# A change to a kernel

A Trainium2 kernel in Tile for eight cores. Each change is traced through the code before it is run; then its result is given, and at the end why.

## The inputs

From the reference program:

~~~python
D_MODEL = 1024
BATCH = 1
SEQ = 256
DEPTH = 2
CHUNK = 64
EPS = 1e-6
N_BRANCHES = 2
D_CONV = D_MODEL
CONV_KERNEL = 31
D_POOL = D_MODEL
POOL_WINDOWS = (2, 4, 8, 16)
N_POOL_GROUPS = len(POOL_WINDOWS)
POOL_GROUP = D_POOL // N_POOL_GROUPS
D_IN = 2 * D_CONV + D_POOL + N_BRANCHES * D_MODEL
N_MOD = 6
PEER_HEADS = 8
PEER_NKEYS = 128
PEER_EXPERTS = PEER_NKEYS * PEER_NKEYS
PEER_DKEY = 256
PEER_DHALF = PEER_DKEY // 2
PEER_TOPK = 16
PEER_BLOCK = 128
kernel_name = "hybrid_gated_conv_pool_peer_encoder"
_drawn_inputs = setup_float32
def setup_float32(seed: int = 0) -> dict:
    key = jax.random.key(0)
    ks = jax.random.split(key, 24)
    f32 = jnp.float32
    L, D = DEPTH, D_MODEL
    nrm = lambda k, shape, s: jax.random.normal(k, shape, f32) * s
    return {
        "x": nrm(ks[0], (BATCH, SEQ, D), 1.0),
        "c": nrm(ks[1], (BATCH, D), 1.0),
        "ada_w": nrm(ks[2], (L, D, N_MOD * D), 0.5 * D ** -0.5),
        "ada_b": nrm(ks[3], (L, N_MOD * D), 0.02),
        "norm1_g": 1.0 + nrm(ks[4], (L, D), 0.05),
        "w_in": nrm(ks[5], (L, D, D_IN), D ** -0.5),
        "b_in": nrm(ks[6], (L, D_IN), 0.02),
        "conv_w": nrm(ks[7], (L, CONV_KERNEL, D_CONV), CONV_KERNEL ** -0.5),
        "conv_b": nrm(ks[8], (L, D_CONV), 0.02),
        "conv_ln_g": 1.0 + nrm(ks[9], (L, D_CONV), 0.05),
        "conv_ln_b": nrm(ks[10], (L, D_CONV), 0.02),
        "w_conv_out": nrm(ks[11], (L, D_CONV, D), D_CONV ** -0.5),
        "pool_w": nrm(ks[12], (L, N_POOL_GROUPS, POOL_GROUP, POOL_GROUP), POOL_GROUP ** -0.5),
        "pool_scale": 0.5 + nrm(ks[13], (L, D_POOL), 0.1),
        "w_out": nrm(ks[14], (L, D, D), D ** -0.5),
        "b_out": nrm(ks[15], (L, D), 0.02),
        "norm2_g": 1.0 + nrm(ks[16], (L, D), 0.05),
        "peer_wq": nrm(ks[17], (L, D, PEER_HEADS * PEER_DKEY), D ** -0.5),
        "peer_keys": nrm(ks[18], (L, PEER_HEADS, 2, PEER_NKEYS, PEER_DHALF), PEER_DHALF ** -0.5),
        "peer_u": nrm(ks[19], (L, PEER_EXPERTS, D), D ** -0.5),
        "peer_v": nrm(ks[20], (L, PEER_EXPERTS, D), 1.0),
        "final_g": 1.0 + nrm(ks[21], (D,), 0.05),
    }
def setup_float32(seed=0):
    import zlib
    import numpy as np
    out = dict(_drawn_inputs(seed))
    spreads = {}
    factors = {'b_in': 3.423, 'conv_b': 2.781, 'conv_ln_b': 3.377}
    for name, (base, spread) in spreads.items():
        noise = np.random.default_rng([zlib.crc32(name.encode()), seed]).standard_normal(out[name].shape)
        drawn = base * np.exp(spread * noise) if base else spread * noise
        out[name] = __import__('jax').numpy.asarray(drawn.astype(out[name].dtype))
    for name, factor in factors.items():
        out[name] = (out[name] * factor).astype(out[name].dtype)
    return out
def setup_inputs():
    return {k: jnp.asarray(v).astype(jnp.bfloat16) for k, v in setup_float32(0).items()}
~~~

## The kernel

This version passes the check below. Parts that the changes do not touch are left out, as marked.

~~~python
import numpy as np
import ml_dtypes
from concourse import mybir
import concourse.bass as bass
BF = mybir.dt.bfloat16
F32 = mybir.dt.float32
H16 = mybir.dt.float16
I32 = mybir.dt.int32
A = mybir.AluOpType
# ... lines 10 to 16 stand in the diff
NCELL = sum((a1 - a0) * nb for a0, a1, nb in CELLS)
def input_shard_spec():
    return {
        "ada_w": (None, None, C8),
        "ada_b": (None, C8),
        "conv_w": (None, None, C8),
# ... lines 23 to 26 left out
        "pool_w": (None, ("core_a", "core_b"), None, "hbm"),
# ... lines 28 to 42 left out
            out[g, t, t] -= 1.0
    return out.astype(ml_dtypes.bfloat16)
def kernel(tc, ins, outs):
    nc = tc.nc
# ... lines 47 to 53 stand in the diff
    iota = np.tile(np.arange(128), (128, 1))
    cmpc = np.zeros((128, 2, 16, 16), np.float32)
    cmpc[:, 0] = np.arange(16) * 16
    cmpc[:, 1] = np.arange(16)
# ... lines 58 to 69 left out
    idb_d = nc.inline_tensor(np.eye(128).astype(ml_dtypes.bfloat16), name="identb")
    from contextlib import ExitStack
    ET = mybir.EngineType
    with ExitStack() as es:
        cp = es.enter_context(tc.sbuf_pool(name="const", bufs=1))
        wp = es.enter_context(tc.sbuf_pool(name="w", bufs=1))
        ip = es.enter_context(tc.sbuf_pool(name="inter", bufs=1))
        pp = es.enter_context(tc.psum_pool(name="ps", bufs=1))
        es.enter_context(tc.manual_schedule(engines={ET.PE, ET.DVE, ET.Activation, ET.Pool, ET.SP}))
        def ps(tag, shape, dt=F32, bufs=2):
# ... lines 80 to 86 stand in the diff
                tot += n
                if tot > limit:
                    tc.add_manual_dep(i.ins, inst.ins.name, SYNC)
                    break
            flight.append((i, nbytes))
            return i
        W = [dict(), dict()]
        done = set()
        KB = 1024
        def load_ada(l):
            t = wp.tile([128, 8, 768], BF, name=f"ada{l}", tag="ada")
            for h in range(3):
                ld(
                    t[:, :, 256 * h : 256 * h + 256],
                    ins["ada_w"][l].rearrange("(k p) q -> p k q", p=128)[:, :, 256 * h : 256 * h + 256],
                    512 * KB,
                )
            W[l]["ada"] = t
        def load_win(l):
# ... lines 106 to 112 stand in the diff
            t = wp.tile([128, 8, 256], BF, name=f"wpp{l}", tag="wn", bufs=2)
            ld(t[:], src[:, :, 2, bass.ds((pid // 2) * 256, 256)], 512 * KB)
            W[l]["wpp"] = t
            t = wp.tile([128, 2, 128], BF, name=f"plw{l}", tag="plw", bufs=1)
            ld(t[:], ins["pool_w"][l, 0].rearrange("(h p) q -> p h q", p=128), 64 * KB)
# ... lines 118 to 124 stand in the diff
            ld(t[:], ins["peer_wq"][l].rearrange("(k p) q -> p k q", p=128), 512 * KB)
            W[l]["wq"] = t
            t = wp.tile([128, 2, 128], BF, name=f"keys{l}", tag="keys", bufs=1)
            ld(t[:], ins["peer_keys"][l, 0].rearrange("s n k -> n s k"), 64 * KB)
            W[l]["keys"] = t
        def load_u(l, i):
            t = wp.tile([128, 1024], BF, name=f"un{l}_{i}", tag="un", bufs=6)
            ld(t[:], ins["peer_u"][l, i * 128 : (i + 1) * 128, :], 256 * KB)
            W[l].setdefault("un", []).append(t)
        def load_v(l, i):
            t = wp.tile([128, 1024], BF, name=f"v{l}_{i}", tag="v", bufs=16)
            ld(t[:], ins["peer_v"][l, i * 128 : (i + 1) * 128, :], 256 * KB)
            W[l].setdefault("v", []).append(t)
        spq = []
        def later(fn, *need):
            spq.append((fn, need))
        def pump():
            while spq and all(n in done for n in spq[0][1]):
# ... lines 143 to 153 stand in the diff
        def rowload(w, name, ap, n, q=None):
            r = used[w]
# ... lines 156 to 195 stand in the diff
        later(lambda: load_sq(1, "wco", "w_conv_out"), "wo0")
        later(lambda: load_sq(1, "wo", "w_out"), "wo0")
        for i in range(16):
            later(lambda i=i: load_u(1, i), f"u0_{i + 10}" if i < 6 else f"u1_{i - 6}")
        for i in range(16):
            later(lambda i=i: load_v(1, i), "v0_1")
        idf = blob_t[:, 0:128].bitcast(F32)
# ... lines 203 to 208 stand in the diff
        class Chan:
            def __init__(self, l):
                R = self.R = {}
                p = "r_"
                if l == 0:
                    R["mg0"] = tile_i([128, 8, 6], F32, "mg0")
                    R["mg1"] = tile_i([128, 8, 6], F32, "mg1")
                    xa = tile_i([128, 2, 8, 128], H16, "xga")
# ... lines 217 to 225 left out
                R["sv"] = tile_i([128, 8, 256], H16, f"svg{l}", "svg")
# ... lines 227 to 245 left out
            def gather(self, n, src, pattern="R p f -> S p R f"):
                inc = self.cc.remote_dma_broadcast_einops(self.aps[n], src, remote_sem=self.sem[n], repeat=pattern)
                self.cc.wait_inc(self.sem[n], inc, acquire=[self.aps[n]])
                return self.aps[n]
            def a2a(self, n, src, pattern):
                inc = self.cc.remote_dma_broadcast_einops(self.aps[n], src, remote_sem=self.sem[n], rearrange=pattern)
                self.cc.wait_inc(self.sem[n], inc, acquire=[self.aps[n]])
                return self.aps[n]
        x0a = tile_i([128, 8, 128], H16, "x0a")
        x0b = tile_i([128, 8, 128], H16, "x0b")
        ch = Chan(0)
        ones = cp.tile([128, 1], BF, name="ones")
        V.memset(ones[:], 1.0 / 1024)
        cols = cp.tile([128, 128], F32, name="cols")
        colb = cp.tile([128, 128], F32, name="colb")
        def col(name, i, n=1):
            w, r = ro[name]
            return (cols if w == "a" else colb)[:, r + i : r + i + n]
        ct_p = ps("sm", [128, 8], BF)
# ... lines 265 to 270 stand in the diff
        V.tensor_mul(cact[:], ctb[:], csg[:])
        rowload("b", "n2", ins["norm2_g"].rearrange("l (k p) -> (l k) p", p=128), 16)
        rowload("b", "lg", ins["conv_ln_g"], 2)
        rowload("b", "lb", ins["conv_ln_b"], 2)
# ... lines 275 to 283 stand in the diff
            for j in js:
                V.tensor_scalar(W[l]["dg"][:, j, :], idb[:], col("cw", 31 * l + j), None, A.mult)
        ec = cp.tile([128, 16], F32, name="ec")
        V.memset(ec[:], float(np.e))
        mhalf = cp.tile([128, 2], F32, name="mhalf")
        V.memset(mhalf[:], -0.5)
        def rms(out, ssum):
            n = ssum.shape[-1]
            V.tensor_scalar(ssum, ssum, 0.0, EPS, A.max, A.add)
            G.tensor_tensor(out, ssum, mhalf[:, 0:n], A.pow)
        def rowbc(out_ps, colap):
            T.matmul(out_ps, colap.broadcast_to([128, 128]), idf, start=True, stop=True)
        def rowbc2(rt, tag="sm"):
            p = ps(tag, [128, 256])
# ... lines 298 to 309 stand in the diff
            else:
                V.tensor_copy(out, in_)
        def mod_send(l):
            ada = W[l]["ada"]
            mp = ps("sm", [128, 6])
            for i in range(6):
                for k in range(8):
                    T.matmul(
                        mp[:, i : i + 1],
                        ada[:, k, i * 128 : (i + 1) * 128],
                        cact[:, k : k + 1],
                        start=(k == 0),
                        stop=(k == 7),
                    )
            ml = tile_i([128, 6], F32, f"ml{l}")
            V.tensor_add(ml[:], mp[:], col("ada_b", 6 * l, 6))
            W[l]["m"] = ch.gather(f"mg{l}", ml[:]).rearrange("p r i -> p (r i)")
            done.add(f"mod{l}")
            pump()
        def mod_first(l):
            d, m = W[l], W[l]["m"]
            d["A1"] = tile_i([128, 8], F32, f"A1_{l}")
            V.scalar_tensor_tensor(d["A1"][:], m[:, 8:16], 1.0, col("n1", 8 * l, 8), A.add, A.mult)
            d["sh1"] = tile_i([128, 8], H16, f"sh1_{l}")
            V.tensor_copy(d["sh1"][:], m[:, 0:8])
        def mod_rest(l):
# ... lines 336 to 341 left out
            for nm, o in (("g1", 16), ("g2", 40)):
# ... lines 343 to 345 left out
                V.tensor_reduce(d[nm][:], tmp[:], axis=X, op=A.add)
            d["gb"] = tile_i([128, 1], F32, f"gb{l}")
            V.tensor_mul(d["gb"][:], d["g1"][:], col("bo", l))
        def bias_z(l, ns=(0, 1, 2, 3)):
            d = W[l]
            bp = ps("sm", [128, 4])
            if "bz" not in d:
                d["bz"] = tile_i([128, 4], F32, f"bz{l}")
            w, o = ro["b_in"]
            for n in ns:
                for k in range(8):
# ... lines 357 to 363 stand in the diff
                T.transpose(tp[:, k * 128 : (k + 1) * 128], src(k), idb[:])
            evac(eng, dst, tp[:])
        def pool_t(l, e0="a", e1="a"):
            d = W[l]
            d["wpt"] = wp.tile([128, 2, 1024], BF, name=f"wpt{l}", tag="wpt", bufs=1)
            for h, e in ((0, e0), (1, e1)):
                tr8(lambda k: d["wpp"][:, k, h * 128 : (h + 1) * 128], e, d["wpt"][:, h, :])
        def pool_w(l):
            d = W[l]
            d["wpool"] = wp.tile([128, 8, 128], H16, name=f"wpoolh{l}", tag="wpool", bufs=1)
            for q in range(2):
                wps = ps("tr", [128, 4, 128])
                for kk in range(4):
                    k = q * 4 + kk
                    for h in range(2):
                        T.matmul(
                            wps[:, kk, :],
                            d["wpt"][:, h, k * 128 : (k + 1) * 128],
                            d["plw"][:, h, :],
                            start=(h == 0),
                            stop=(h == 1),
                        )
                evac("a" if q else "v", d["wpool"][:, q * 4 : q * 4 + 4, :], wps[:])
            done.add(f"pool{l}")
            pump()
        def keys_t(l, e0="a", e1="v"):
            d = W[l]
            d["wqt"] = wp.tile([128, 2, 1024], BF, name=f"wqt{l}", tag="wpt", bufs=1)
            for h, e in ((0, e0), (1, e1)):
                tr8(lambda k: d["wq"][:, k, h * 128 : (h + 1) * 128], e, d["wqt"][:, h, :])
            kp = ps("tr", [128, 256], BF)
            for h in range(2):
# ... lines 396 to 405 stand in the diff
                    for h in range(2):
                        T.matmul(
                            mpp[:, kk, h * 128 : (h + 1) * 128],
                            d["wqt"][:, h, k * 128 : (k + 1) * 128],
                            d["kt"][:, h, :],
                            start=True,
                            stop=True,
                        )
                for kk in range(2):
                    k = 2 * q + kk
                    if kk:
# ... lines 417 to 422 stand in the diff
                    T.matmul(
                        qp[:, h : h + 1],
                        d["wq"][:, k, h * 128 : (h + 1) * 128],
                        d["sh2h"][:, k : k + 1],
                        start=(k == 0),
                        stop=(k == 7),
                    )
            qs = tile_i([128, 2], H16, f"qs{l}", "qs")
            V.tensor_copy(qs[:], qp[:])
            bp = ps("sm", [128, 256])
            for h in range(2):
                T.matmul(
                    bp[:, h * 128 : (h + 1) * 128],
                    qs[:, h : h + 1].broadcast_to([128, 128]),
                    d["kt"][:, h, :],
                    start=True,
# ... lines 439 to 445 stand in the diff
        def U(n, engs="av"):
            for j in range(n):
                l, i = uq_.pop(0)
                t = wp.tile([128, 8, 128], BF, name=f"ut{l}_{i}", tag="ut", bufs=16)
                un = W[l]["un"][i]
                tr8(lambda k: un[:, k * 128 : (k + 1) * 128], engs[j % len(engs)], t[:].rearrange("p k e -> p (k e)"))
                W[l].setdefault("ut", []).append(t)
                done.add(f"u{l}_{i}")
                pump()
        xr = tile_i([128, 256], F32, "xr")
        def sumsq(bs, n):
            sq = tile_i([128, 256], BF, f"sq{n}", "sq", 2)
            st = tile_i([128, 2], F32, f"st{n}", "st", 2)
            sp = ps("sm", [128, 2])
# ... lines 460 to 465 left out
        FILL = {}
        def fill(key):
            for f in FILL.get(key, ()):
                f()
        def scale_x(l, xg, bs):
            d = W[l]
            if "hA" not in d:
                d["hA"] = tile_i([128, 8, 256], H16, f"hA{l}", "hA")
            for k in range(8):
                o = d["hA"][:, k, :].rearrange("p (b t) -> p b t", b=2)
                for b in bs:
                    V.tensor_scalar(o[:, b], xg(b)[:, k, :], d["A1"][:, k : k + 1], None, A.mult)
        def z_mm(l, dst, ns, lo, hi):
            d = W[l]
            for k in range(8):
                for n in ns:
                    T.matmul(dst[n][:, lo:hi], d["win"][:, n, k, :], d["hA"][:, k, lo:hi], start=(k == 0), stop=(k == 7))
        def row_rms(l, rt):
            rb_p = rowbc2(rt)
# ... lines 485 to 511 stand in the diff
            sig(0)
# ... lines 513 to 521 stand in the diff
            sig(3)
            fill((l, "conv"))
            uc = tile_i([128, 256], H16, f"uc{l}", "uc")
            uq = tile_i([128, 256], BF, f"uq{l}", "sq", 2)
            V.tensor_scalar(uc[:], cv[:], col("cb", l), None, A.add)
            S.activation(uq[:], cv[:], F.Square, bias=col("cb", l))
            sp = ps("sm", [128, 4])
            for q, u in enumerate((uc, uq)):
                for b in range(2):
                    T.matmul(sp[:, 2 * q + b : 2 * q + b + 1], u[:, b * 128 : (b + 1) * 128], ones[:], start=True, stop=True)
# ... lines 532 to 552 left out
            sv = tile_i([128, 256], H16, f"svv{l}", "sx", 2)
            V.tensor_mul(sv[:], nf[:], nsg[:])
            svg = ch.gather("sv", sv[:])
            fill((l, "sv"))
            pt = tile_i([128, 2, 128], H16, f"pt{l}", "nsg")
            for b in range(2):
                zq = ps("mm", [128, 128])
                for k in range(8):
                    T.matmul(
                        zq[:], d["hA"][:, k, b * 128 : (b + 1) * 128], d["wpool"][:, k, :], start=(k == 0), stop=(k == 7)
                    )
                S.activation(pt[:, b, :], zq[:], F.Copy, scale=rt[:, b : b + 1])
            fill((l, "sv2"))
            po = ps("mm", [128, 256])
# ... lines 567 to 579 stand in the diff
            xa = tile_i([128, 256], F32, f"xa{l}", "f1", 2)
            V.tensor_scalar(xa[:], xr[:], d["gb"][:], None, A.add)
            fill((l, "y"))
            op = ps("mm", [128, 256])
            for k in range(8):
                T.matmul(op[:], d["wo"][:, k, :], yg[:, k, :], start=(k == 0), stop=(k == 7))
            done.add(f"wo{l}")
            xb = tile_i([128, 256], H16, f"xb{l}", "sx", 2)
            V.scalar_tensor_tensor(xb[:], op[:], d["g1"][:], xa[:], A.mult, A.add)
            d["xgb"] = ch.gather("xgb", xb[:])
            V.scalar_tensor_tensor(xr[:], op[:], d["g1"][:], xa[:], A.mult, A.add)
# ... lines 591 to 605 left out
        def topk_pairs(l, b, t16):
# ... lines 607 to 640 left out
            eq = tile_i([128, 2, 16, 16], BF, f"eq{l}{b}", "zz")
            V.tensor_tensor(
# ... lines 643 to 645 left out
                A.is_equal,
            )
            V.tensor_tensor(eq[:], eq[:], sif[:].unsqueeze(2).broadcast_to([128, 2, 16, 16]), A.mult)
            pl = tile_i([128, 3, 16], F32, f"pl{l}{b}", "pl", 2)
            V.tensor_reduce(
                pl[:, 0:2, :].rearrange("p h k -> p (h k)"), eq[:].rearrange("p h k a -> p (h k) a"), axis=X, op=A.add
            )
            return pl, ex
        def topk_send(l, b, plex):
            pl, ex = plex
            rz = tile_i([128, 1], F32, f"rz{l}{b}", "rz", 2)
            V.tensor_reduce(rz[:], ex[:], axis=X, op=A.add)
# ... lines 658 to 696 stand in the diff
            grv = gr.rearrange("p r (i q) -> p i r q", q=16)
            for c in cs:
                a = act[:, 4 * c : 4 * c + 4, b * 128 : (b + 1) * 128].rearrange("p i (r q) -> p i r q", q=16)
                V.tensor_tensor(a, a, grv[:, 4 * c : 4 * c + 4], A.mult)
        def v_mm(l, act, b, banks, rng):
            for i in rng:
                for n in range(2):
                    T.matmul(
                        banks[n],
                        act[:, i, b * 128 : (b + 1) * 128],
                        W[l]["v"][i][:, n * 512 : (n + 1) * 512],
# ... lines 708 to 717 left out
            xs = ps("sm", [128, 128])
# ... lines 719 to 722 left out
        def peer(l, tail):
            d = W[l]
            xg, sg = d["xgb"], d["sgb"]
            ss = tile_i([128, 2], F32, f"ssb{l}", "ssb")
            V.tensor_reduce(ss[:], sg.rearrange("p r b -> p b r"), axis=X, op=A.add)
            rt = tile_i([128, 2], F32, f"rtb{l}", "rtb")
            rms(rt[:], ss[:])
            def score(b):
                sp = ps("mm", [128, 256])
                for k in range(8):
                    T.matmul(sp[:], xg[:, k, b * 128 : (b + 1) * 128], d["wka"][:, k, :], start=(k == 0), stop=(k == 7))
                t = tile_i([128, 2, 128], F32, f"s{l}{b}", "s", 2)
                return sp, t
            def score_out(b, sp, t):
                V.scalar_tensor_tensor(
                    t[:].rearrange("p h n -> p (h n)"), sp[:], rt[:, b : b + 1], d["bs"][:], A.mult, A.add
                )
                return t
            s0 = score(0)
            rb_p = rowbc2(rt)
            rb = tile_i([128, 256], H16, f"rbb{l}", "rbb")
# ... lines 744 to 749 stand in the diff
                    h2[:, k : k + 2, :], xg[:, k : k + 2, :], rb[:].unsqueeze(1).broadcast_to([128, 2, 256]), A.mult
                )
            for k in range(4, 8):
                G.tensor_tensor(h2[:, k, :], xg[:, k, :], rb[:], A.mult)
            for k in range(8):
                S.activation(
                    h2[:, k, :], h2[:, k, :], F.Identity, scale=d["A2"][:, k : k + 1], bias=d["sh2"][:, k : k + 1]
                )
            s1 = score_out(1, *s1)
            act = tile_i([128, 16, 256], H16, f"act{l}", "act")
            fill((l, "u0"))
            vq = ps("vo", [128, 1024], bufs=1)
            first = [ps("mm", [128, 256])[:], ps("mm", [128, 256])[:], vq[:, 0:256], vq[:, 512:768]]
# ... lines 763 to 765 left out
            for e in range(4):
                S.activation(act[:, e, :], first[e], F.Gelu)
            def u_mm(rng):
                for i in rng:
                    ap = ps("mm", [128, 2, 256])
                    for e in range(2):
                        for k in range(8):
                            T.matmul(ap[:, e, :], d["ut"][2 * i + e][:, k, :], h2[:, k, :], start=(k == 0), stop=(k == 7))
                    S.activation(act[:, 2 * i : 2 * i + 2, :], ap[:], F.Gelu)
            t0 = topk_keys(l, 0, s0)
            p0 = topk_pairs(l, 0, t0)
# ... lines 777 to 794 stand in the diff
            bk0 = [vo[:, 0:512], vo[:, 512:1024]]
            v_mm(l, act, 0, bk0, range(16))
            gate(act, 1, gr1)
            fill((l, "va"))
            or0 = out_send(l, 0, bk0)
            bk1 = [ps("mm", [128, 512])[:], ps("mm", [128, 512])[:]]
            v_mm(l, act, 1, bk1, range(0, 8))
            fill((l, "vb"))
            out_sum(l, 0, or0)
            tail(0)
# ... lines 805 to 846 stand in the diff
        def tail0(b):
            bsl = slice(b * 128, (b + 1) * 128)
            xb = tile_i([128, 128], H16, f"xba{b}", "xba", 2)
            V.tensor_copy(xb[:], xr[:, bsl])
            ch.gather(f"xga{b}", xb[:])
            st = sumsq((b,), f"a{b}")
            st_a[b] = ch.gather(f"sga{b}", st)
            if b == 0:
                scale_x(1, lambda b: xga[:, b], (0,))
        def z_half():
# ... lines 857 to 884 stand in the diff
            V.tensor_scalar(xf[:], xr[:, bsl], col("fg", 0), None, A.mult)
            st = sumsq((b,), f"f{b}")
            tp = ps("sm", [128, 128], BF)
            T.transpose(tp[:], xf[:], idb[:])
# ... lines 889 to 891 left out
            sg = ch.gather(f"sgf{b}", st)
            if b:
                finish(0)
            st_a[b] = (xo, sg)
            if b:
                finish(1)
        def finish(b):
            xo, sg = st_a[b]
            ss = tile_i([128, 1], F32, f"ssf{b}")
            V.tensor_reduce(ss[:], sg.rearrange("p r b -> p b r"), axis=X, op=A.add)
            rt = tile_i([128, 1], F32, f"rtf{b}")
# ... lines 903 to 908 left out
~~~

## The check

Each version is built for the chip and then run in the instruction-level simulator with its race detector on. The run must end, and the outputs must be finite and agree with the reference within bounds. A version can fail by a data race, a semaphore race, a deadlock, NaN or inf, wrong values, a read of memory that it has not written, or a refusal by the build. The simulator fills memory that was never written with NaN and refuses most reads of bytes that still belong to an earlier tile. Tile gives a tile its slot at its first write; tiles of one tag take their slots in the order in which the code first writes them, while other ready work may be reordered; a deadlock over slots is found when the kernel is built. The race detector takes semaphore waits and drains, with what follows from them, as order. Queue order serves between TensorE's matmuls and transposes, except in the row-tile case below; on another engine it does not order a compute instruction's write after an earlier compute instruction's read, whatever the distance. It also counts as data races, when nothing orders them, two engines on one PSUM bank and 32-partition quadrant, reads included; two matmuls from different row tiles of one tiling mode into one bank and quadrant; and two Pool instructions in which different Q7 cores both read or both write the same 16 partitions, the cores being counted from each operand's start partition. A wait on an engine's compute instruction covers its earlier compute instructions. Most reads of SBUF or PSUM bytes last written under another tensor's name are refused, padding included.

## Change 1, to the kernel above

~~~diff
--- before.py
+++ after.py
@@ -10,7 +10,6 @@
 F = mybir.ActivationFunctionType
 X = mybir.AxisListType.X
 RG = [list(range(8))]
-INFLIGHT = 1024 * 1024
 C8 = ("core_a", "core_b", "hbm")
 EPS = 1e-6
 CELLS = ((0, 2, 16), (2, 4, 5), (4, 16, 3))
@@ -47,7 +46,6 @@
     ins = {k: v[tuple(slice(None) for _ in v.shape)] for k, v in ins.items()}
     V, G, S, T = nc.vector, nc.gpsimd, nc.scalar, nc.tensor
     dma = nc.sync.dma_start
-    pid = nc.sync.partition_id()
     band_d = nc.inline_tensor(_bands(), name="bands")
     oh_d = nc.inline_tensor(np.eye(8, dtype=np.float32), name="onehots")
     code = [a * 16 + b for a0, a1, nb in CELLS for a in range(a0, a1) for b in range(nb)]
@@ -80,7 +78,9 @@
             return pp.tile(shape, dt, name=tag, tag=tag, bufs=bufs)
         SYNC = mybir.DependencyInfo(mybir.DependencyClass.Sync, mybir.DependencyReason.SCHED_ONLY)
         flight = []
-        def ld(dst, src, nbytes, limit=INFLIGHT):
+        lim = [2048 * 1024]
+        def ld(dst, src, nbytes):
+            limit = lim[0]
             i = dma(dst, src)
             tot = nbytes
             for inst, n in reversed(flight):
@@ -106,7 +106,9 @@
             t = wp.tile([128, 4, 8, 128], BF, name=f"win{l}", tag="win")
             src = ins["w_in"][l].rearrange("(k p) (j q) -> p k j q", p=128, q=1024)
             for n, j in enumerate((1, 0, 3, 4)):
-                ld(t[:, n], src[:, :, j, bass.ds(pid * 128, 128)], 512 * KB)
+                for h in range(2):
+                    hs = slice(4 * h, 4 * h + 4)
+                    ld(t[:, n, hs], src[:, hs, j, bass.ds(pid * 128, 128)], 256 * KB)
             W[l]["win"] = t
         def load_wpp(l):
             src = ins["w_in"][l].rearrange("(k p) (j q) -> p k j q", p=128, q=1024)
@@ -118,7 +120,9 @@
             W[l]["plw"] = t
         def load_sq(l, nm, key):
             t = wp.tile([128, 8, 128], BF, name=f"{nm}{l}", tag=nm, bufs=1)
-            ld(t[:], ins[key][l].rearrange("(k p) q -> p k q", p=128), 512 * KB)
+            for h in range(2):
+                hs = slice(4 * h, 4 * h + 4)
+                ld(t[:, hs], ins[key][l].rearrange("(k p) q -> p k q", p=128)[:, hs], 256 * KB)
             W[l][nm] = t
         def load_wq(l):
             t = wp.tile([128, 8, 256], BF, name=f"wq{l}", tag="wn", bufs=2)
@@ -143,11 +147,11 @@
                 spq.pop(0)[0]()
         cin = cp.tile([8, 128], BF, name="cin")
         dma(cin[:], ins["c"][0].rearrange("(k p) -> k p", p=128))
-        idb = cp.tile([128, 128], BF, name="idb")
-        S.dma_start(idb[:], idb_d[:])
         ra = cp.tile([128, 128], BF, name="ra")
         rb_ = cp.tile([128, 128], BF, name="rb_")
+        dmy = cp.tile([128, 1], F32, name="dmy")
         V.memset(ra[:], 0.0)
+        V.memset(dmy[:], 0.0)
         V.memset(rb_[:], 0.0)
         ro = {}
         used = {"a": 0, "b": 0}
@@ -156,40 +160,50 @@
             ro.setdefault(name, (w, r))
             (q or S.dma_start)((ra if w == "a" else rb_)[r : r + n, :], ap)
             used[w] = r + n
+        def table(f):
+            S.activation(dmy[:], dmy[:], f)
+        rowload("a", "cw", ins["conv_w"].rearrange("l k c -> (l k) c"), 62)
+        idb = cp.tile([128, 128], BF, name="idb")
+        S.dma_start(idb[:], idb_d[:])
         load_ada(0)
         rowload("a", "ada_b", ins["ada_b"].rearrange("l (i q) -> (l i) q", q=128), 12)
-        rowload("a", "cw", ins["conv_w"].rearrange("l k c -> (l k) c"), 62)
         rowload("a", "n1", ins["norm1_g"].rearrange("l (k p) -> (l k) p", p=128), 16)
         rowload("a", "cb", ins["conv_b"], 2)
-        for l in range(2):
-            rowload(
-                "a", "b_in", ins["b_in"][l].rearrange("(j q) -> j q", q=1024)[:, bass.ds(pid * 128, 128)], 5, q=dma
-            )
-        oh = cp.tile([128, 8], F32, name="oh")
-        xin = cp.tile([128, 2, 128], BF, name="xin")
-        dma(xin[:], ins["x"][0].rearrange("(b p) d -> p b d", p=128)[:, :, bass.ds(pid * 128, 128)])
-        dma(oh[:], oh_d[bass.ds(pid, 1), :].broadcast_to([128, 8]))
+        table(F.Sigmoid)
         xnat = []
         for b in range(2):
             t = wp.tile([128, 1024], BF, name=f"xnat{b}", tag="v", bufs=16)
             ld(t[:], ins["x"][0, b * 128 : (b + 1) * 128, :], 256 * KB)
             xnat.append(t)
+        pid = nc.sync.partition_id()
         load_win(0)
+        for l in range(2):
+            rowload(
+                "b", "b_in", ins["b_in"][l].rearrange("(j q) -> j q", q=1024)[:, bass.ds(pid * 128, 128)], 5, q=dma
+            )
         blob_t = cp.tile([128, blob.shape[1]], I32, name="blob")
         ld(blob_t[:], blob_d[:], 400 * KB)
         load_wpp(0)
-        for i in range(6):
+        oh = cp.tile([128, 8], F32, name="oh")
+        xin = cp.tile([128, 2, 128], BF, name="xin")
+        dma(xin[:], ins["x"][0].rearrange("(b p) d -> p b d", p=128)[:, :, bass.ds(pid * 128, 128)])
+        dma(oh[:], oh_d[bass.ds(pid, 1), :].broadcast_to([128, 8]))
+        load_wq(0)
+        for i in range(4):
             load_u(0, i)
+        lim[0] = 1024 * KB
         band = cp.tile([128, 2, 256], BF, name="band")
         ld(band[:], band_d[bass.ds(pid // 2, 1)].rearrange("o (h p) t -> p (o h) t", p=128), 128 * KB)
         load_sq(0, "wco", "w_conv_out")
+        load_u(0, 4)
+        load_u(0, 5)
         load_sq(0, "wo", "w_out")
-        load_wq(0)
-        later(lambda: load_ada(1), "mod0")
         for i in range(6, 16):
             later(lambda i=i: load_u(0, i), f"u0_{i - 6}")
+        later(lambda: load_ada(1), "mod0")
         for i in range(16):
             later(lambda i=i: load_v(0, i), "mod0")
+        later(lambda: lim.__setitem__(0, 512 * KB))
         later(lambda: load_win(1), "z0")
         later(lambda: load_wpp(1), "pool0")
         later(lambda: load_wq(1), "keys0")
@@ -203,6 +217,7 @@
         iot = blob_t[:, 128:384]
         cmpt = blob_t[:, 384:640].bitcast(BF)
         iob = blob_t[:, 640:704].bitcast(BF)
+        iota8 = cp.tile([128, 128, 8], BF, name="iota8")
         codes = blob_t[:, 704 : 704 + NCELL]
         def tile_i(shape, dt, name, tag=None, bufs=1):
             return ip.tile(shape, dt, name=name, tag=tag or name, bufs=bufs)
@@ -265,6 +280,9 @@
         T.transpose(ct_p[:], cin[:], idb[:8, :8])
         ctb = cp.tile([128, 8], F32, name="ctb")
         V.tensor_copy(ctb[:], ct_p[:])
+        cols_p = ps("sm", [128, 128], BF)
+        T.transpose(cols_p[:], ra[:], idb[:])
+        V.tensor_copy(cols[:], cols_p[:])
         csg = cp.tile([128, 8], F32, name="csg")
         S.activation(csg[:], ctb[:], F.Sigmoid)
         cact = cp.tile([128, 8], H16, name="cact")
@@ -275,9 +293,6 @@
         rowload("b", "psc", ins["pool_scale"], 2)
         rowload("b", "bo", ins["b_out"], 2)
         rowload("b", "fg", ins["final_g"].unsqueeze(0), 1)
-        cols_p = ps("sm", [128, 128], BF)
-        T.transpose(cols_p[:], ra[:], idb[:])
-        V.tensor_copy(cols[:], cols_p[:])
         def diag(l, js):
             if "dg" not in W[l]:
                 W[l]["dg"] = wp.tile([128, 31, 128], BF, name=f"dg{l}", tag="dg", bufs=1)
@@ -298,12 +313,10 @@
             for b in range(2):
                 rowbc(p[:, b * 128 : (b + 1) * 128], rt[:, b : b + 1])
             return p
-        wrm = cp.tile([128, 512], BF, name="wrm")
-        G.memset(wrm[:], 0.0)
         def warm(n):
             t = ps("tr", [128, 512])
             for _ in range(n):
-                T.matmul(t[:], idb[:], wrm[:], start=True, stop=True)
+                T.matmul(t[:], idb[:], cmpt, start=True, stop=True)
         def evac(eng, out, in_):
             if eng == "a":
                 S.activation(out, in_, F.Copy)
@@ -357,7 +370,7 @@
                     T.matmul(bp[:, n : n + 1], d["win"][:, n, k, :], d["sh1"][:, k : k + 1], start=(k == 0), stop=(k == 7))
             for n in ns:
                 c = o + 5 * l + (1, 0, 3, 4)[n]
-                V.tensor_add(d["bz"][:, n : n + 1], bp[:, n : n + 1], cols[:, c : c + 1])
+                V.tensor_add(d["bz"][:, n : n + 1], bp[:, n : n + 1], colb[:, c : c + 1])
         def tr8(src, eng, dst):
             tp = ps("tr", [128, 1024], BF)
             for k in range(8):
@@ -396,10 +409,11 @@
                 T.transpose(kp[:, h * 128 : (h + 1) * 128], d["keys"][:, h, :], idb[:])
             d["kt"] = wp.tile([128, 2, 128], BF, name=f"kt{l}", tag="kt", bufs=1)
             V.tensor_copy(d["kt"][:].rearrange("p h n -> p (h n)"), kp[:])
-        def keys_w(l):
+        def keys_w(l, qs):
             d = W[l]
-            d["wka"] = wp.tile([128, 8, 256], H16, name=f"wka{l}", tag="wka", bufs=1)
-            for q in range(4):
+            if "wka" not in d:
+                d["wka"] = wp.tile([128, 8, 256], H16, name=f"wka{l}", tag="wka", bufs=1)
+            for q in qs:
                 mpp = ps("tr", [128, 2, 256])
                 for kk in range(2):
                     k = 2 * q + kk
@@ -417,6 +431,8 @@
                         V.tensor_scalar(d["wka"][:, k, :], mpp[:, kk], d["A2"][:, k : k + 1], None, A.mult)
                     else:
                         S.activation(d["wka"][:, k, :], mpp[:, kk], F.Copy, scale=d["A2"][:, k : k + 1])
+        def keys_b(l):
+            d = W[l]
             qp = ps("sm", [128, 2])
             for h in range(2):
                 for k in range(8):
@@ -439,7 +455,7 @@
                     stop=True,
                 )
             d["bs"] = tile_i([128, 256], F32, f"bs{l}", "bs")
-            V.tensor_copy(d["bs"][:], bp[:])
+            S.activation(d["bs"][:], bp[:], F.Copy)
             done.add(f"keys{l}")
             pump()
         uq_ = [(l, i) for l in range(2) for i in range(16)]
@@ -485,27 +501,22 @@
             rb = tile_i([128, 256], F32, f"rb{l}", "rb")
             S.activation(rb[:], rb_p[:], F.Copy)
             return rb
-        def mixer(l, rt, zv, zlo, rb):
+        def mixer(l, rt, zv, zlo):
             d = W[l]
             dst = {0: zv[:, 0:256], 1: zv[:, 512:768]}
             z_mm(l, dst, (0, 1), zlo, 256)
             if l == 0:
                 bias_z(0, (0, 1))
-            if rb is None:
-                rb = row_rms(l, rt)
+            rb = row_rms(l, rt)
             dst[2] = ps("mm", [128, 256])
             dst[3] = ps("mm", [128, 256])
             z_mm(l, dst, (2, 3), 0, 256)
-            if l == 0:
-                bias_z(0, (2, 3))
-            done.add(f"z{l}")
-            pump()
             zz = tile_i([128, 4, 256], H16, f"zz{l}", "zz")
-            sg = tile_i([128, 4, 256], H16, f"sgm{l}", "sgm")
+            sg = tile_i([128, 3, 256], H16, f"sgm{l}", "sgm")
             def zev(n):
                 V.tensor_tensor(zz[:, n, :], dst[n], rb[:], A.mult)
             def sig(n):
-                S.activation(sg[:, n, :], zz[:, n, :], F.Sigmoid, bias=d["bz"][:, n : n + 1])
+                S.activation(sg[:, max(n - 1, 0), :], zz[:, n, :], F.Sigmoid, bias=d["bz"][:, n : n + 1])
             up = tile_i([128, 286], H16, f"up{l}", "up")
             G.memset(up[:, 0:30], 0.0)
             zev(0)
@@ -513,9 +524,13 @@
             zev(1)
             V.scalar_tensor_tensor(up[:, 30:286], zz[:, 1, :], d["bz"][:, 1:2], sg[:, 0, :], A.add, A.mult)
             fill((l, "preconv"))
-            cv = ps("mm", [128, 256])
+            cv = ps("sm", [128, 256])
             for j in range(31):
                 T.matmul(cv[:], d["dg"][:, j, :], up[:, j : j + 256], start=(j == 0), stop=(j == 30))
+            if l == 0:
+                bias_z(0, (2, 3))
+            done.add(f"z{l}")
+            pump()
             zev(2)
             zev(3)
             sig(2)
@@ -567,13 +582,13 @@
             for b in range(2):
                 T.matmul(po[:], pt[:, b, :], band[:, b, :], start=(b == 0), stop=(b == 1))
             yp = tile_i([128, 256], H16, f"yp{l}", "yp")
-            V.scalar_tensor_tensor(yp[:], po[:], col("psc", l), sg[:, 3, :], A.mult, A.mult)
+            V.scalar_tensor_tensor(yp[:], po[:], col("psc", l), sg[:, 2, :], A.mult, A.mult)
             fill((l, "sv3"))
             cp_ = ps("mm", [128, 256])
             for k in range(8):
                 T.matmul(cp_[:], d["wco"][:, k, :], svg[:, k, :], start=(k == 0), stop=(k == 7))
             y = tile_i([128, 256], H16, f"y{l}", "nf")
-            V.tensor_mul(y[:], cp_[:], sg[:, 2, :])
+            V.tensor_mul(y[:], cp_[:], sg[:, 1, :])
             yb = tile_i([128, 256], H16, f"yb{l}", "sx", 2)
             V.tensor_add(yb[:], y[:], yp[:])
             yg = ch.gather("y", yb[:])
@@ -658,39 +673,36 @@
             V.reciprocal(rz[:], rz[:])
             V.tensor_scalar(pl[:, 2, :], ex[:], rz[:], None, A.mult)
             return ch.a2a(f"pr{b}", pl[:], "R (S q) j k -> S q j R k")
-        def oh_head(l, b, pr, oog):
-            kp = ps("sm", [128, 3, 16])
-            for j in range(3):
-                T.transpose(kp[:, j, :], pr[:, j].rearrange("q r k -> q (r k)"), idf[:16, :16])
-            ksb = tile_i([128, 16], BF, f"ksb{l}{b}", "ksb", 2)
-            V.tensor_copy(ksb[:], kp[:, 1, :])
-            ks = tile_i([128, 3, 16], F32, f"ks{l}{b}", "ks", 2)
-            V.tensor_copy(ks[:], kp[:])
-            kn = tile_i([128, 3, 16], F32, f"kn{l}{b}", "kn", 2)
-            V.tensor_scalar(kn[:], ks[:], -1.0, None, A.mult)
-            V.tensor_tensor(
-                oog[:, 1],
-                iob.unsqueeze(1).broadcast_to([128, 16, 128]),
-                ksb[:].unsqueeze(2).broadcast_to([128, 16, 128]),
-                A.is_equal,
-            )
-            return ks, kn
-        def oh_tail(l, b, kk, oog, nv=10):
-            ks, kn = kk
-            o1 = oog[:, 0]
-            for q in range(16):
-                if q < nv:
-                    V.tensor_scalar(o1[:, q, :], iob, ks[:, 0, q : q + 1], ks[:, 2, q : q + 1], A.is_equal, A.mult)
-                else:
-                    t = tile_i([128, 128], F32, f"sqd{l}{b}{q}", "sqd", 2)
-                    S.activation(t[:], iob, F.Square, bias=kn[:, 0, q : q + 1])
-                    S.activation(o1[:, q, :], t[:], F.Relu, bias=ks[:, 2, q : q + 1], scale=kn[:, 2, q : q + 1])
-        def g_mm(l, b, oog, engs="aaaa"):
-            gs = oog[:, 2].rearrange("p a c -> p (a c)").rearrange("p (i q) -> p i q", q=16)
+        def oh_views(oog):
+            return [oog[:, j].rearrange("p a c -> p (a c)").rearrange("p (n q) -> p n q", q=16) for j in range(3)]
+        def onehots(l, b, pr, oog, js):
+            key = f"ks{b}"
+            if key not in W[l]:
+                kp = ps("sm", [128, 3, 16])
+                for j in range(3):
+                    T.transpose(kp[:, j, :], pr[:, j].rearrange("q r k -> q (r k)"), idf[:16, :16])
+                ks = tile_i([128, 3, 16], H16, f"ks{l}{b}", "ks", 2)
+                V.tensor_copy(ks[:], kp[:])
+                W[l][key] = ks
+            ks = W[l][key]
+            o = oh_views(oog)
+            for j in js:
+                for h in range(2):
+                    hs = slice(8 * h, 8 * h + 8)
+                    V.tensor_tensor(
+                        o[j][:, :, hs],
+                        iota8[:],
+                        ks[:, j, hs].unsqueeze(1).broadcast_to([128, 128, 8]),
+                        A.is_equal,
+                    )
+                if j == 0:
+                    V.tensor_tensor(o[0], o[0], ks[:, 2, :].unsqueeze(1).broadcast_to([128, 128, 16]), A.mult)
+        def g_mm(l, b, oog, engs="avav"):
+            o1, o2, gs = oh_views(oog)
             for w in range(4):
                 gp = ps("tr", [128, 4, 128])
                 for q in range(4):
-                    T.matmul(gp[:, q, :], oog[:, 1, 4 * w + q, :], oog[:, 0, 4 * w + q, :], start=True, stop=True)
+                    T.matmul(gp[:, q, :], o2[:, :, 4 * w + q], o1[:, :, 4 * w + q], start=True, stop=True)
                 evac(engs[w], gs[:, :, 4 * w : 4 * w + 4].rearrange("p i q -> p q i"), gp[:])
             return ch.a2a(f"gr{b}", gs.rearrange("p (s i) q -> p s (i q)", s=8), "R p S f -> S p R f")
         def gate(act, b, gr, cs=range(4)):
@@ -744,6 +756,7 @@
             S.activation(rb[:], rb_p[:], F.Copy)
             s1 = score(1)
             s0 = score_out(0, *s0)
+            table(F.Gelu)
             h2 = tile_i([128, 8, 256], H16, f"h2{l}", "hA")
             for k in (0, 2):
                 V.tensor_tensor(
@@ -777,18 +790,19 @@
             t1 = topk_keys(l, 1, s1)
             pr0 = topk_send(l, 0, p0)
             p1 = topk_pairs(l, 1, t1)
-            u_mm(range(2, 5))
+            for i in (2, 3, 4):
+                fill((l, f"u{i}"))
+                u_mm([i])
             oog = wp.tile([128, 3, 16, 128], H16, name=f"oog{l}", tag="ada")
-            kk0 = oh_head(l, 0, pr0, oog)
+            onehots(l, 0, pr0, oog, (1,))
             pr1 = topk_send(l, 1, p1)
-            u_mm(range(5, 6))
-            oh_tail(l, 0, kk0, oog)
-            u_mm(range(6, 8))
-            fill((l, "u"))
+            onehots(l, 0, pr0, oog, (0,))
+            for i in (5, 6, 7):
+                fill((l, f"u{i}"))
+                u_mm([i])
             gr0 = g_mm(l, 0, oog)
-            kk1 = oh_head(l, 1, pr1, oog)
-            oh_tail(l, 1, kk1, oog)
             fill((l, "g"))
+            onehots(l, 1, pr1, oog, (1, 0))
             gr1 = g_mm(l, 1, oog)
             gate(act, 0, gr0)
             vo = ps("vo", [128, 1024], bufs=1)
@@ -805,42 +819,44 @@
             v_mm(l, act, 1, bk1, range(8, 16))
             done.add(f"v{l}_1")
             pump()
+            table(F.Sigmoid)
             or1 = out_send(l, 1, bk1)
             fill((l, "or"))
             out_sum(l, 1, or1)
             tail(1)
-        x_p = ps("tr", [128, 256], BF)
+        diag(0, range(14))
+        mod_send(0)
+        ssx = tile_i([128, 2], F32, "ssx")
+        sqx = tile_i([128, 1024], BF, "sqx", "zz")
         for b in range(2):
-            T.transpose(x_p[:, b * 128 : (b + 1) * 128], xin[:, b, :], idb[:])
-        warm(8)
-        mod_send(0)
-        V.tensor_copy(xr[:], x_p[:])
-        ssx = tile_i([128, 2], F32, "ssx")
-        sqx = tile_i([128, 1024], BF, "sqx", "sgm")
-        for b in range(2):
-            tr8(lambda k: xnat[b][:, k * 128 : (k + 1) * 128], "v", (x0a, x0b)[b][:].rearrange("p k t -> p (k t)"))
+            tr8(lambda k: xnat[b][:, k * 128 : (k + 1) * 128], "va"[b], (x0a, x0b)[b][:].rearrange("p k t -> p (k t)"))
             S.activation(sqx[:], xnat[b][:], F.Square, scale=1.0 / 32, accum_out=ssx[:, b : b + 1])
+        rt0 = tile_i([128, 2], F32, "rt0")
+        diag(0, range(14, 24))
+        mod_first(0)
+        scale_x(0, lambda b: (x0a, x0b)[b][:], (0, 1))
+        rms(rt0[:], ssx[:])
         cb_p = ps("sm", [128, 128], BF)
         T.transpose(cb_p[:], rb_[:], idb[:])
         V.tensor_copy(colb[:], cb_p[:])
-        rt0 = tile_i([128, 2], F32, "rt0")
-        rms(rt0[:], ssx[:])
-        rb0 = row_rms(0, rt0)
-        diag(0, range(16))
-        warm(8)
-        mod_first(0)
-        scale_x(0, lambda b: (x0a, x0b)[b][:], (0, 1))
-        FILL[(0, "preconv")] = [lambda: diag(0, range(16, 31)), lambda: U(1, "a")]
+        G.tensor_copy(iota8[:], iob.unsqueeze(2).broadcast_to([128, 128, 8]))
+        def residual():
+            x_p = ps("tr", [128, 256], BF)
+            for b in range(2):
+                T.transpose(x_p[:, b * 128 : (b + 1) * 128], xin[:, b, :], idb[:])
+            V.tensor_copy(xr[:], x_p[:])
+        FILL[(0, "preconv")] = [lambda: diag(0, range(24, 31))]
         FILL[(0, "conv")] = [lambda: mod_rest(0)]
-        FILL[(0, "ln")] = [lambda: U(1, "a"), lambda: pool_t(0, "a", "v"), lambda: warm(2)]
-        FILL[(0, "sv")] = [lambda: pool_w(0)]
-        FILL[(0, "sv2")] = [lambda: U(1)]
-        FILL[(0, "sv3")] = [lambda: U(1, "v")]
-        FILL[(0, "y")] = [lambda: keys_t(0), lambda: U(1), lambda: keys_w(0)]
-        FILL[(0, "xb")] = [lambda: mod_send(1), lambda: U(4)]
+        FILL[(0, "ln")] = [lambda: pool_t(0, "a", "v"), lambda: U(1, "a")]
+        FILL[(0, "sv")] = [lambda: pool_w(0), residual]
+        FILL[(0, "sv2")] = [lambda: keys_t(0, "a", "v")]
+        FILL[(0, "sv3")] = [lambda: U(1, "a")]
+        FILL[(0, "y")] = [lambda: keys_w(0, range(4)), lambda: U(1), lambda: keys_b(0)]
+        FILL[(0, "xb")] = [lambda: U(3)]
         zv = ps("vo", [128, 1024], bufs=1)
-        mixer(0, rt0[:], zv, 0, rb0)
-        U(7)
+        mixer(0, rt0, zv, 0)
+        for i in (2, 3, 4, 5, 6):
+            FILL[(0, f"u{i}")] = [lambda: U(2, "a")]
         rta = tile_i([128, 2], F32, "rta")
         st_a = {}
         zn = {}
@@ -857,28 +873,29 @@
             zn["zv"] = ps("vo", [128, 1024], bufs=1)
             z_mm(1, {0: zn["zv"][:, 0:256], 1: zn["zv"][:, 512:768]}, (0, 1), 0, 128)
         xga = ch.xga
-        FILL[(0, "g")] = [lambda: U(4, "a")]
+        FILL[(0, "u4")].append(lambda: mod_send(1))
+        FILL[(0, "g")] = [lambda: U(3, "a")]
         FILL[(0, "va")] = [lambda: diag(1, range(16))]
         FILL[(0, "vb")] = [lambda: mod_first(1), lambda: mod_rest(1), lambda: diag(1, range(16, 31))]
-        FILL[(0, "or")] = [z_half, lambda: bias_z(1), lambda: pool_t(1, "a", "a"), lambda: pool_w(1)]
+        FILL[(0, "or")] = [z_half, lambda: bias_z(1), lambda: pool_t(1, "a", "a")]
         peer(0, tail0)
         ch.close()
         ch = Chan(1)
-        warm(3)
+        pool_w(1)
+        ssa = tile_i([128, 2], F32, "ssa")
         scale_x(1, lambda b: xga[:, b], (1,))
-        ssa = tile_i([128, 2], F32, "ssa")
         for b in range(2):
             V.tensor_reduce(ssa[:, b : b + 1], st_a[b].rearrange("p r b -> p b r"), axis=X, op=A.add)
         rms(rta[:], ssa[:])
-        FILL[(1, "preconv")] = [lambda: U(1, "a")]
-        FILL[(1, "ln")] = [lambda: U(2, "a"), lambda: warm(3)]
+        FILL[(1, "ln")] = [lambda: U(1, "a"), lambda: keys_t(1, "a", "v")]
         FILL[(1, "sv")] = [lambda: U(1)]
         FILL[(1, "sv2")] = [lambda: U(1)]
-        FILL[(1, "sv3")] = [lambda: U(1, "v"), lambda: warm(2)]
-        FILL[(1, "y")] = [lambda: keys_t(1), lambda: U(1), lambda: keys_w(1)]
-        FILL[(1, "xb")] = [lambda: U(4)]
-        mixer(1, rta[:], zn["zv"], 128, None)
-        U(1)
+        FILL[(1, "sv3")] = [lambda: keys_w(1, (0,)), lambda: U(1, "a")]
+        FILL[(1, "y")] = [lambda: keys_w(1, (1, 2, 3)), lambda: U(1, "a"), lambda: keys_b(1)]
+        FILL[(1, "xb")] = [lambda: U(2)]
+        mixer(1, rta, zn["zv"], 128)
+        for i in (2, 3, 4):
+            FILL[(1, f"u{i}")] = [lambda: U(2, "a")]
         def tail1(b):
             bsl = slice(b * 128, (b + 1) * 128)
             xf = tile_i([128, 128], BF, f"xf{b}", "xf", 2)
~~~

### Trace

1. Hunks in order.
   - `INFLIGHT` goes. `lim` becomes a mutable limit read in `ld`.
   - `pid` moves below the first loads.
   - `load_win` and `load_sq` load in halves.
   - `cw` moves to the first rows of `ra`, and `b_in` moves to `rb_`. `dmy` and `table` are new.
   - `wq0` loads earlier. `ada1` loads after the `u0` loads.
   - `iota8` is new in `const`, and `wrm` goes.
   - `cols_p` is transposed earlier. `bias_z` reads `colb`.
   - `keys_w(l, qs)` and `keys_b` split the old function. `bs` is evacuated by ACT.
   - `mixer`: `rb` is always computed inside, `sg` has 3 planes, `cv` moves to tag `sm`, and `bias_z(0,(2,3))` follows the convolution.
   - `onehots` and `oh_views` replace `oh_head` and `oh_tail`. `g_mm` reads strided views.
   - `peer` fills `u2` to `u7`.
   - The prologue and most `FILL` lists are rearranged. `sqx` moves to tag `zz`, and `mod_send(1)` moves to `u4`.

2. Load limit. `limit = lim[0]` is 2 MB, then 1 MB, then 512 KB. At 512 KB a 512 KB load exceeds the limit at the newest flight entry and gets a Sync edge from it. Every such edge points from an older DMA of the same queue to a newer one, so no cycle forms. The `later(lambda: lim.__setitem__...)` entry has an empty `need`, and `all()` of nothing is true, so it pops.

3. Is `pid` read before it is set? `load_ada(0)` and the `xnat` loads do not use it. `load_win(0)` is the first printed user and follows the assignment. Lines 58 to 69 are left out; no printed line shows a use there. The half loads are `t[:, n, hs]` = [128,4,128] against `src[:, hs, j, ...]` = [128,4,128], covering k 0-3 and 4-7.

4. Row tables. `ra` holds `cw` 0-61, `ada_b` 62-73, `n1` 74-89 and `cb` 90-91. All are issued before the `ra` transpose, and `V.memset(ra[:], 0.0)` fills the rest. `rb_` has `b_in` at 0-4 and 5-9, so `o` = 0 and `c = 5*l + (1,0,3,4)[n]` hits the right rows. The later `b` rows follow from 10. `colb` is written before `mixer(0,...)`, its first reader. `mod_send`, `mod_first` and `diag` read `cols`, which is ready by then. This closes.

5. `dmy` is zeroed by V before any `table` call. Its in-place ACT results (sigmoid, gelu) are finite and feed nothing.

6. U counts, layer 0, against `W[1]["ada"]`. `mod_send(1)` needs `load_ada(1)` already traced, and the FIFO puts that behind `load_u(0,15)`, which needs `u0_9`. Could the key be missing at `u4`?
   - ln 1, sv3 1, y 1, xb 3 make 6 (`u0_0` to `u0_5`). u2 makes 8 and u3 makes 10.
   - At `u0_9`, `pump` pops `load_u(0,15)` and then `load_ada(1)`, since `mod0` is done.
   - u4 runs `U(2)` and then the appended `mod_send(1)`, so the key exists.
   - u5 makes 14 and u6 makes 16. `u_mm([7])` reads `ut` 14 and 15, both present; `u_mm([2])` reads 4 and 5, with 8 present.

7. After that the same pump runs on: the `v0` loads, the limit, `load_win(1)` (`z0`), `load_wpp(1)` (`pool0`), `load_wq(1)` (`keys0`, set in `keys_b`), the two `load_sq(1)` (`wo0`). All those marks are set earlier. `load_u(1,0)` pops at `u0_10` and `load_u(1,2)` at `u0_12`, before `g` runs `U(3,"a")`. Layer 1: 3 + ln 1 + sv 1 + sv2 1 + sv3 1 + y 1 + xb 2 = 10, then three times 2 gives 16. `u_mm([5])` reads 10 and 11. `load_u(1,15)` pops at `u1_9`, inside xb, and `load_v(1,*)` follows because `v0_1` is set.

8. Slots. `ada` has one buffer: `ada0`, `ada1`, `oog0`, then `oog1`. `mod_send(1)` is the last reader of `ada1` and precedes the first `onehots` write. `ada1` waits only on `mod_send(0)`. PE reaches `mod_send(1)` after the `u0_9` transposes, so the SP load ahead of `ada1` does not wait on anything behind it. Tag `v`: `xnat` 2 plus 16 `v0` tiles; the last two wait for `xnat` readers in the prologue. `wn`: `wpp0`, `wq0`, `wpp1`, `wq1`; `wpp0` ends in `pool_t(0)` and `wq0` in `keys_b(0)`. No cycle.

9. `wpt` has one buffer. Layer 0: `pool_t` (ln), `pool_w` (sv), `keys_t` (sv2), `keys_w` (y). Layer 1: `pool_t(1)` in `or`, `pool_w(1)` after `Chan(1)`, `keys_t(1)` in ln. Each overwrite follows the reader. `keys_w(1,(0,))` then `(1,2,3)` covers q 0-3 once and needs `A2`, made by `mod_rest(1)` in `vb`. The `if "wka" not in d` test keeps one tile.

10. `cv` in `sm`, two slots. Layer 0 order: `bp01`, `rb_p`, `cv`, `bp23`, `sp`. `cv` waits for `bp01` (the V adds precede `zev(0)`). `bp23` waits for `rb_p`, read by ACT into `rb`. `sp` waits for `cv`, whose printed readers `uc` and `uq` precede it. Lines 532 to 552 are left out; the printed lines have the statistics work on `uc` and `uq`. DVE stands at the `bp23` add until PE finishes the convolution, which needs only `up` and `dg`, both produced earlier on DVE. No deadlock. V and ACT both read `cv`; this is the bank × quadrant pair that the Trainium skill's PSUM page calls a collision, and they touch one tensor, for which Tile orders the pair. dst[2] and dst[3] keep the two `mm` slots until `zev`.

11. `sg`: `max(n-1,0)` gives sig(0)→0, sig(2)→1, sig(3)→2. `y` reads plane 1 and `yp` plane 2. Plane 0 serves `up`. sig(1) is never called in the printed lines.

12. `sqx` is 2048 B and `zz` is 2048 B. Both squares precede `zz0`. `residual` writes `xr` in sv; the first printed reader in the mixer is `xa`, later.

13. `iota8` is written whole by Pool from `iob` (SBUF, start partition 0). Pool neighbours `rt0` and `memset(up)` also start at partition 0, so each Q7 core keeps its own partitions. DVE reads it across engines under a Tile wait.

14. `onehots`. `iota8` values up to 127 are exact in bf16. `ks` in fp16 holds indices below 128 exactly and the weight with a small relative rounding; the product went to fp16 before too. `o[j]` is [128,128,16]; the halves 0:8 and 8:16 cover it. Plane 0 is then multiplied by `ks[:,2,:]` along q. In `g_mm`, `o2[:, :, 4w+q]` as stationary and `o1` as moving (step 16 elements) give sum over p of o2[p,m]·o1[p,n], the old product. `gs` keeps its old (i q) layout. For batch 1, `onehots` rewrites planes 0 and 1 after `g_mm(0)` read them, an overwrite Tile tracks. `ks0` and `ks1` fit two slots.

15. Channels: `mg1` is declared in `Chan(0)`, is sent once, and all cores share the order. `mod_first(1)` in `vb` reads it later, before `tail(0)` scales with `A1`. Lines 227 to 245, where semaphores are made, are left out; `self.sem[n]` is indexed by name.

16. `warm` now multiplies `cmpt`, 256 int32 viewed as 512 bf16, written by the blob load. Space: +2048 `iota8`, +32 `dmy`, against −1024 `wrm`, −1024 `sqd`, −384 `kn` and −512 `sgm`; it shrinks.

17. Weighing. No certain fault was met. The riskiest new access is `mod_send(1)` reading `ada1` between a deferred load and the `oog` reuse of the slot. It closes through `u0_9` being done in the `u3` fill and `FILL[(0, "u4")].append(...)` running before `oog` is first written. Remaining risk lies in `cv` on `sm` and the channel lines left out. The forecast is a pass.

Verdict before the run: it passes the check (chance of passing: 84 in 100).

### Result

The version passed the check.

## Why change 1 passed

A near version deadlocked:

~~~text
concourse.bass_interp.DeadlockException: Deadlock detected!
Tile un0_6_643 (needed by I-644, InstDMACopy from kernel.py::84) is waiting for a slot of tag 'un' of pool 'w' (bufs=6); all of that tag's slots are held by un0_0_158, un0_1_160, un0_2_162, un0_3_164, un0_4_171, un0_5_173.
Tile mm_431 (needed by I-432, InstMatmult from kernel.py::529) is waiting for a slot of tag 'mm' (without tag= or offset=, a tile's tag is its name) of pool 'ps' (bufs=2); all of that tag's slots are held by mm_398, mm_399.
If the tiles on a line above must be live at the same time, raise bufs= for their tag or give some of them another tag.
[cut]
~~~

From that version to this one:

~~~diff
--- before.py
+++ after.py
@@ -525,5 +525,5 @@
             V.scalar_tensor_tensor(up[:, 30:286], zz[:, 1, :], d["bz"][:, 1:2], sg[:, 0, :], A.add, A.mult)
             fill((l, "preconv"))
-            cv = ps("mm", [128, 256])
+            cv = ps("sm", [128, 256])
             for j in range(31):
                 T.matmul(cv[:], d["dg"][:, j, :], up[:, j : j + 256], start=(j == 0), stop=(j == 30))
@@ -848,9 +848,9 @@
         FILL[(0, "preconv")] = [lambda: diag(0, range(24, 31))]
         FILL[(0, "conv")] = [lambda: mod_rest(0)]
-        FILL[(0, "ln")] = [lambda: pool_t(0, "a", "v"), lambda: keys_t(0, "a", "a")]
+        FILL[(0, "ln")] = [lambda: pool_t(0, "a", "v"), lambda: U(1, "a")]
         FILL[(0, "sv")] = [lambda: pool_w(0), residual]
-        FILL[(0, "sv2")] = [lambda: U(1, "v")]
-        FILL[(0, "sv3")] = [lambda: keys_w(0, (0,)), lambda: U(1, "a")]
-        FILL[(0, "y")] = [lambda: keys_w(0, (1, 2, 3)), lambda: U(1), lambda: keys_b(0)]
+        FILL[(0, "sv2")] = [lambda: keys_t(0, "a", "v")]
+        FILL[(0, "sv3")] = [lambda: U(1, "a")]
+        FILL[(0, "y")] = [lambda: keys_w(0, range(4)), lambda: U(1), lambda: keys_b(0)]
         FILL[(0, "xb")] = [lambda: U(3)]
         zv = ps("vo", [128, 1024], bufs=1)
~~~

The closest place is `cv`. In the mixer, `dst[2]` and `dst[3]` hold both `mm` slots until `zev(2)` and `zev(3)` on VectorE. In layer 0, `bias_z(0, (2, 3))` now stands between the convolution and those calls. Its `V.tensor_add` waits for matmuls that sit behind the convolution on TensorE.

With `cv = ps("mm", [128, 256])` this closes a circle: the convolution waits for a slot, the slot for `zev`, `zev` for the add ahead of it, and the add for the convolution. The near run reports it: `mm_431` waits at `kernel.py::529`, and `mm_398` and `mm_399` are `dst[2]` and `dst[3]`, the two `mm` tiles that the mixer writes before `cv`. `un0_6_643` is a follow-on: the transpose that would free `un0_0_158` is queued behind the convolution. `cv = ps("sm", [128, 256])` breaks the circle. The deciding rule, slots plus in-order queues, comes from the code and the message.

The near version has a second circle, not shown in the printed message and not run alone. `keys_t` in the `ln` fill writes `wqt` into the single `wpt` slot before `pool_w` reads `wpt`. Its `kp` needs a `tr` slot whose evacuation waits for that slot, and `pool_w` is queued behind `kp`. The passing version runs `keys_t` in `sv2`, after `pool_w`.

On a chip. No chip run of this version is shown, and a pass in the simulator leaves that open.

The trace in hindsight. The forecast was right. Step 10 decided it: it notes that `dst[2]` and `dst[3]` keep both `mm` slots and that VectorE stands at the `bp23` add until the convolution ends, and finds `cv` safe in `sm`. Step 9 closes the `wpt` order that the near version breaks.

One detail of step 10 is false: it has all of `up` produced on DVE, but `G.memset(up[:, 0:30], 0.0)` fills the first 30 columns on Pool. That memset waits for nothing behind the convolution, so the finding stands. Step 10's "`sp` waits for `cv`" assumes strict slot rotation; `bp23` is released by its adds too. Step 17 names `ada1` as the riskiest access, though step 10's place was closer.

Steps 3, 10 and 15 leaned on left-out lines. The pass settles those doubts for the simulator only.

To carry over. When work is moved between a PSUM tile's allocation and its evacuation, list who holds every slot of the tag and follow each in-order queue for a circle; for a one-buffer tag, check that the old tile's last reader is issued before the new tile's writer can block that reader's queue.
